# A change to a kernel

A Trainium2 kernel in Tile. Each change is traced through the code before it is run; then its result is given, and at the end why.

## The inputs

From the reference program:

~~~python
D_MODEL = 2048
BATCH = 1
SEQ = 1024
DEPTH = 1
PLE_DIM = 256
D_MIX = D_MODEL
D_GLA = D_MIX // 2
D_SB = D_MIX - D_GLA
GLA_HEADS = 4
GLA_DK = (D_GLA // 2) // GLA_HEADS
GLA_DV = D_GLA // GLA_HEADS
GLA_GATE_RANK = 16
GLA_TAU = 16.0
GLA_CHUNK = 64
SB_HEADS = 8
SB_DH = D_SB // SB_HEADS
SB_BLOCK = 128
EPS = 1e-6
GLA_QK = GLA_HEADS * GLA_DK
SPLITS = [GLA_QK, GLA_QK, D_GLA, D_GLA, GLA_GATE_RANK, D_SB, D_SB, D_SB, D_SB]
D_IN = sum(SPLITS)
kernel_name = "hybrid_gla_stickbreaking_parallel_heads"
_drawn_inputs = setup_inputs
def setup_inputs(seed: int = 0) -> dict:
    key = jax.random.key(seed)
    ks = jax.random.split(key, 12)
    f32 = jnp.float32
    x = jax.random.normal(ks[0], (BATCH, SEQ, D_MODEL), f32)
    p = jax.random.normal(ks[1], (DEPTH, BATCH, SEQ, PLE_DIM), f32)
    g_pre = 1.0 + 0.02 * jax.random.normal(ks[2], (DEPTH, D_MODEL), f32)
    w_in = jax.random.normal(ks[3], (DEPTH, D_MODEL, D_IN), f32) * D_MODEL ** -0.5
    w_a2 = jax.random.normal(ks[4], (DEPTH, GLA_GATE_RANK, GLA_QK), f32) * GLA_GATE_RANK ** -0.5
    b_a = 0.1 * jax.random.normal(ks[5], (DEPTH, GLA_QK), f32)
    g_gla_head = 1.0 + 0.02 * jax.random.normal(ks[6], (DEPTH, GLA_DV), f32)
    w_out = jax.random.normal(ks[7], (DEPTH, D_MIX, D_MODEL), f32) * D_MIX ** -0.5
    g_post = 1.0 + 0.02 * jax.random.normal(ks[8], (DEPTH, D_MODEL), f32)
    w_ple_gate = jax.random.normal(ks[9], (DEPTH, D_MODEL, D_MODEL), f32) * D_MODEL ** -0.5
    b_ple_gate = 0.02 * jax.random.normal(ks[10], (DEPTH, D_MODEL), f32)
    w_ple_proj = jax.random.normal(ks[11], (DEPTH, PLE_DIM, D_MODEL), f32) * PLE_DIM ** -0.5
    return {"x": x, "p": p, "g_pre": g_pre, "w_in": w_in, "w_a2": w_a2, "b_a": b_a,
            "g_gla_head": g_gla_head, "w_out": w_out, "g_post": g_post,
            "w_ple_gate": w_ple_gate, "b_ple_gate": b_ple_gate, "w_ple_proj": w_ple_proj}
def setup_inputs(seed=0):
    import zlib
    import numpy as np
    out = dict(_drawn_inputs(seed))
    spreads = {}
    factors = {}
    for name, (base, spread) in spreads.items():
        noise = np.random.default_rng([zlib.crc32(name.encode()), seed]).standard_normal(out[name].shape)
        drawn = base * np.exp(spread * noise) if base else spread * noise
        out[name] = __import__('jax').numpy.asarray(drawn.astype(out[name].dtype))
    for name, factor in factors.items():
        out[name] = (out[name] * factor).astype(out[name].dtype)
    return out
~~~

## The kernel

This version passes the check below. Parts that the changes do not touch are left out, as marked.

~~~python
from collections import deque
import functools
import heapq
import itertools
import numpy as np
import concourse.bass as bass
from concourse import mybir
from concourse._compat import with_exitstack
F32 = mybir.dt.float32
F32R = mybir.dt.float32r
U8 = mybir.dt.uint8
U16 = mybir.dt.uint16
QT = 256
AF = mybir.ActivationFunctionType
ALU = mybir.AluOpType
P = 128
D = 2048
T = 1024
HT = 512
KT = D // P
HALVES = (0, 1)
GLA_HEADS = 4
SB_HEADS = 8
DK = 128
TAU = 16.0
EPS = 1e-6
PLE = 256
LEVELS = (64, 32, 16, 8, 4, 2, 1)
OFF_GQ, OFF_GK, OFF_GV, OFF_GG, OFF_LR = 0, 512, 1024, 2048, 3072
OFF_SQ, OFF_SK, OFF_SV, OFF_SG = 3088, 4112, 5136, 6160
def unit_offsets():
    offs = []
    for h in range(GLA_HEADS):
        offs += [OFF_GK + P * h, OFF_GQ + P * h, OFF_GV + 2 * P * h, OFF_GV + 2 * P * h + P]
    for h in range(SB_HEADS):
        offs += [OFF_SK + P * h, OFF_SQ + P * h, OFF_SV + P * h]
    return offs
RATE_GLA = 1.0
W0, W1, WG, WO = 5, 5, (5, 5, 3), 2
RATE_SB = 0.9
W3 = 4
V_MID, V_END, VW = ("X", "X"), ("E", "E"), 3
L1, L2, PERIOD = 8, 8, 5
W = 2 * HT
KP = KT // 2
LAG = 10
RATE_BG = 0.5
RATE_TAIL = 1.1
LAST_11 = 4
PACE_QKV, PACE_TAIL = 15, 4
@with_exitstack
def layer(ctx, tc, xT, w_in, w_gate, w_lr, w_a2, b_a, g_pre, g_head, w_out, g_post,
          w_g, b_g, w_p, pT, ident, masks, sel_in, out):
    nc = tc.nc
    V, A, G, PE = nc.vector, nc.scalar, nc.gpsimd, nc.tensor
    dma = nc.sync.dma_start
    dma2 = nc.sync.dma_start
    const = ctx.enter_context(tc.tile_pool(name="const", bufs=1))
    def gap(pool, n):
        pool.tile([P, n // 4], F32, name=f"gap{len(gaps)}")
        gaps.append(n)
    gaps = []
    gap(const, 128)
    act = ctx.enter_context(tc.tile_pool(name="act", bufs=1))
    top = ctx.enter_context(tc.tile_pool(name="top", bufs=1, side="right"))
    gap(top, 224)
    w_open = tc.tile_pool(name="w", bufs=4, side="right")
    wpool = w_open.__enter__()
    dram = ctx.enter_context(tc.tile_pool(name="dram", bufs=1, space=bass.MemoryType.DRAM))
    psum = ctx.enter_context(tc.tile_pool(name="psum", bufs=1, space=bass.MemoryType.PSUM))
    serial = [0]
    def nm(base):
        serial[0] += 1
        return f"{base}_{serial[0]}"
    def ps(tag):
        bufs = {"dn": 4, "z": 2, "t": 1, "o": 1}[tag]
        return psum.tile([P, HT], F32, tag=tag, name=nm(tag), bufs=bufs)
    def load_const(ap, dt=F32):
        t = const.tile(list(ap.shape), dt, name=nm("c"))
        dma(t, ap)
        return t
    def mm(o, lhsT, rhs, start, stop):
        PE.matmul(o, lhsT, rhs, start=start, stop=stop)
    def f(t):
        return t.bitcast(F32)
    A.preload_act_table_set("natural_log_exp_and_others")
    gpre_s = const.tile(list(g_pre.shape), F32, name=nm("c"))
    G.dma_start(gpre_s, g_pre)
    gap(const, 192)
    ones_r = const.tile([P, P], F32R, name="ones_r")
    def split(hi, lo, src, eng=None):
        A.activation(hi, src, AF.Copy)
        (eng or V).tensor_tensor(lo, src, f(hi), op=ALU.subtract)
    def raw_tile():
        return wpool.tile([P, HT], F32, tag="raw", name=nm("raw"), bufs=2)
    new_raw = [raw_tile]
    turn_raw = [0]
    lo_eng = [V]
    def wload(src):
        n = src.shape[-1]
        with tc.high_priority(offset=700):
            raw = new_raw[turn_raw[0] % len(new_raw)]()
            turn_raw[0] += 1
            hi = wpool.tile([P, HT], F32R, tag="hi", name=nm("hi"))
            lo = wpool.tile([P, HT], F32R, tag="lo", name=nm("lo"))
            dma(raw[:, :n], src)
            split(hi[:, :n], lo[:, :n], raw[:, :n], lo_eng[turn_raw[0] % len(lo_eng)])
        return hi, lo
    def act_wide(hf, kp):
        return (act.tile([P, W], F32R, tag=f"h{hf}_{kp}", name=nm("ah")),
                act.tile([P, W], F32R, tag=f"l{hf}_{kp}", name=nm("al")))
    def part(t, k):
        return t[:, (k % 2) * HT:(k % 2 + 1) * HT]
    def front(t):
        return t[:, :QT]
    def back(t):
        return t[:, QT:][:, ::-1]
    def mixed(out, a, b, fn):
        fn(out[:, :QT], front(a), front(b))
        fn(out[:, QT:], back(a), back(b))
    def times(out, a, b):
        V.tensor_tensor(out, a, b, op=ALU.mult)
    def parts(pairs):
        return [tuple(part(t, i) for t in pair) for pair in pairs for i in range(2)]
    def dense(wsrc, acts, halves, evac):
        out_ps = {hf: ps("dn") for hf in halves}
        for q in range(KT // 4):
            hi, lo = wload(wsrc[q])
            for kk in range(4):
                k = 4 * q + kk
                sl = slice(kk * P, (kk + 1) * P)
                for hf in halves:
                    ah, al = acts[hf][k]
                    mm(out_ps[hf], hi[:, sl], ah, k == 0, False)
                    mm(out_ps[hf], lo[:, sl], ah, False, False)
                    mm(out_ps[hf], hi[:, sl], al, False, k == KT - 1)
                if k < KT - 1:
                    step()
        for hf in halves:
            with tc.high_priority(offset=300):
                evac(hf, out_ps[hf])
        step()
    urgent, jobs, beside = deque(), deque(), deque()
    rate = [0.0, 0.0]
    pace = [0, PACE_QKV]
    def advance(queue):
        while queue:
            if next(queue[0], None) is not None:
                return True
            queue.popleft()
        return False
    def step():
        advance(urgent)
        pace[0] += 1
        if pace[0] % pace[1] == 0:
            advance(beside)
        rate[0] += rate[1]
        while rate[0] >= 1.0:
            rate[0] -= 1.0
            advance(jobs)
    def column_sums(z, src, hi, lo):
        split(hi, lo, src)
        mm(z, ones_r, hi, True, False)
        mm(z, ones_r, lo, False, True)
    def rsqrt_mean(acc, n, dst, new):
        z = ps("z")
        column_sums(z, acc, new(F32R), new(F32R))
        a, y, t = new(), new(), new()
        V.tensor_scalar(a, z, 1.0 / n, EPS, op0=ALU.mult, op1=ALU.add)
        A.activation(y, a, AF.Ln)
        A.activation(y, y, AF.Exp, scale=-0.5)
        V.tensor_tensor(t, y, y, op=ALU.mult)
        V.tensor_tensor(t, t, a, op=ALU.mult)
        V.tensor_scalar(t, t, -0.5, 1.5, op0=ALU.mult, op1=ALU.add)
        dst = y if dst is None else dst
        V.tensor_tensor(dst, y, t, op=ALU.mult)
        return dst
    def new_rstd(hf):
        return const.tile([P, HT], F32, tag=f"rstd{hf}", name=nm("rstd"))
    rstd = {}
    def U(n):
        return [w_in[n, q] for q in range(4)]
    x_act = {hf: [None] * KT for hf in HALVES}
    pair = {}
    acc = {}
    lr_ps = {0: ps("t"), 1: ps("o")}
    first = [{hf: ps("dn") for hf in HALVES} for _ in range(2)]
    with tc.tile_pool(name="start", bufs=1) as sp:
        ones = sp.tile([P, P], F32, name="ones")
# ... lines 190 to 192 left out
        for _ in range(14):
            mm(warm[:, :P], ones, ones, True, True)
        lr_raw = sp.tile([P, KT, 16], F32, name="lr_raw")
        lr_w = sp.tile([P, KT, 32], F32, name="lr_w")
# ... lines 197 to 199 left out
        def square(hf, k, raw):
            if k == 0:
                acc[hf] = new_rstd(hf)
                A.activation(acc[hf], raw, AF.Square)
                return
            sq = sp.tile([P, HT], F32, tag=f"sq{hf}", name=nm("sq"), bufs=2)
            A.activation(sq, raw, AF.Square)
            V.tensor_tensor(acc[hf], sq, acc[hf], op=ALU.add)
        def three(n, hf, k, w):
            ah, al = x_act[hf][k]
            (hi, lo), sl = w[n], slice(k % 4 * P, (k % 4 + 1) * P)
            mm(first[n][hf], hi[:, sl], ah, k == 0, False)
            mm(first[n][hf], lo[:, sl], ah, False, False)
            mm(first[n][hf], hi[:, sl], al, False, k == KT - 1)
        for q in range(4):
            w = [wload(w_in[n, q]) for n in range(2)]
            for kk in range(4):
                k = 4 * q + kk
                for hf in HALVES:
                    raw = sp.tile([P, HT], F32, tag="xraw", name=nm("xraw"), bufs=20)
                    with tc.high_priority(offset=2000 if k == 0 and hf == 0 else 0):
                        dma(raw, part(xT[hf, k // 2], k))
                    raws[hf].append(raw)
                    if k % 2 == 0:
                        pair[hf] = act_wide(hf, k // 2)
                    ah, al = (part(t, k) for t in pair[hf])
                    x_act[hf][k] = (ah, al)
                    A.activation(ah, raw, AF.Copy, scale=gpre_s[:, k:k + 1])
                    V.scalar_tensor_tensor(al, raw, gpre_s[:, k:k + 1], f(ah), op0=ALU.mult,
                                           op1=ALU.subtract)
                    squares_left.append((hf, k, raw))
                    if len(squares_left) > LAG:
                        square(*squares_left.popleft())
                    three(0, hf, k, w)
                    if q < 3:
                        three(1, hf, k, w)
                    if (k, hf) == (1, 1):
                        dma(lr_raw, w_lr)
                        V.tensor_tensor(lr_w[:, :, :16], lr_raw,
                                        gpre_s.rearrange("p (k o) -> p k o", o=1).to_broadcast([P, KT, 16]),
                                        op=ALU.mult)
            for hf in HALVES:
                for g in range(4):
                    PE.matmul(lr_ps[hf][32 * g:32 * g + 32], lr_w[:, 4 * q + g], raws[hf][4 * q + g],
                              start=q == 0, stop=q == 3, tile_position=(0, 32 * g))
        for hf in HALVES:
            for k in range(KT - 4, KT):
                three(1, hf, k, w)
        idn, gpost_s, bg_s, ba_s, ghead_s = (load_const(a) for a in (ident, g_post, b_g, b_a, g_head))
        gap(const, 64)
        while squares_left:
            square(*squares_left.popleft())
    o_d = [[dram.tile([P, W], F32, name=f"o_d{kp}_{hf}") for kp in range(KP)] for hf in HALVES]
    og_d = [[dram.tile([P, W], F32, name=f"og_d{n}_{hf}") for n in range(KP)] for hf in HALVES]
    keep = ctx.enter_context(tc.tile_pool(name="keep", bufs=1, reuse_waits="tile"))
    with tc.tile_pool(name="att", bufs=1, reuse_waits="tile") as ap:
        BUFS = {"u": 12, "E": 2, "X": 2, "s": 2, "q": 1, "v": 1, "b": 1, "st": 2, "o": 1, "eb": 4}
        GLA_BUFS = {"a2": 1, "a2c": 2, "sg": 1, "lr": 1, "kt": 1, "o2": 1, "mask": 1}
        SB_BUFS = {"E2": 2, "s2": 2, "X2": 1}
        own = [tc.tile_pool(name="gla", bufs=1, reuse_waits="tile")]
        own.append(own[0].__enter__())
        def to_sb():
            own[0].__exit__(None, None, None)
            own[0] = tc.tile_pool(name="sb", bufs=1, reuse_waits="tile")
            own[1] = own[0].__enter__()
        def at(tag, shape=(P, HT), dt=F32):
            pool, bufs = (ap, BUFS[tag]) if tag in BUFS else (own[1], {**GLA_BUFS, **SB_BUFS}[tag])
            return pool.tile(list(shape), dt, tag=tag, name=nm(tag), bufs=bufs)
        state_tags = itertools.cycle(("st", "st", "sg"))
        eb_gap = []
        lrT = at("lr", dt=F32R)
        mask_s = at("mask", (P, 8 * QT), U8)
        dma(mask_s, masks)
        sel = at("E")
        dma(sel[:, :P + 4], sel_in)
        sel_r = at("X", (P, P), F32R)
        V.tensor_copy(sel_r, sel[:, :P])
        pick = const.tile([P, 4], F32, name="pick")
        gap(const, 224)
        V.tensor_copy(pick, sel[:, P:P + 4])
        def evac_plain(dst, scale=None, paired=True):
            def scaled(out, a, b):
                V.scalar_tensor_tensor(out, a, scale, b, op0=ALU.mult, op1=ALU.mult)
            def go(hf, p):
                dst[hf] = at("u")
                fn = times if scale is None else scaled
                if paired:
                    mixed(dst[hf], p, rstd[hf], fn)
                else:
                    fn(dst[hf], p, rstd[hf])
            return go
        def evac_turned(dst, parts):
            def go(hf, p):
                vt = at("v")
                if parts == 1:
                    mixed(vt, p, rstd[hf], times)
                    dst[hf] = at("u")
                else:
                    times(vt, p, rstd[hf])
                    dst[hf] = (at("u", dt=F32R), at("u", dt=F32R))
                urgent.append(turn(vt, dst[hf], parts))
            return go
        def turn_by_dma(src, n, mid, tag):
            pl = at(mid, (P, 2 * n), U16)
            A.activation(pl.rearrange("p (two n) -> p two n", two=2),
                         src.bitcast(U16)[:, :2 * n].rearrange("p (n two) -> p two n", two=2), AF.Copy)
            tt = at(tag, (P, 2 * n), U16)
            nc.sync.dma_start(tt.rearrange("p (c t) -> p c t", t=P), pl, transpose=True)
            return tt.rearrange("p (two c t) -> p two c t", two=2, t=P)
        def turn(vt, dst, parts):
            w = turn_by_dma(vt, HT, V_MID[parts - 1], V_END[parts - 1])
            for _ in range(VW):
                yield 1
            full = dst if parts == 1 else at("o")
            V.tensor_copy(full.bitcast(U16).rearrange("p (c t two) -> p two c t", c=4, two=2), w)
            if parts == 2:
                split(*dst, full)
            yield 1
        def view(t, start, *dims):
            return bass.AP(t.tensor, t.offset + start, [t.ap[0]] + [list(d) for d in dims])
        def keys(t, hl):
            return view(t, 0, (QT + hl, 2), (2 * hl, P // hl), (1, hl))
        def queries(t, hl):
            return view(t, hl, (QT - hl, 2), (2 * hl, P // hl), (1, hl))
        def four(t):
            return t.rearrange("p (s c t) -> p s c t", s=2, t=P)
        def ch(t, c):
            return t[:, c * P:(c + 1) * P]
        def gla(h, kp, qp, vp):
            while urgent:
                yield 1
            a2, a2h = at("a2", (P, P)), at("X", (P, P), F32R)
            dma2(a2, w_a2[:, h * P:(h + 1) * P])
            split(a2h, a2, a2)
            V.tensor_scalar(a2, a2, pick[:, 1:2], None, op0=ALU.mult)
            V.scalar_tensor_tensor(a2, f(a2h), pick[:, 0:1], a2, op0=ALU.mult, op1=ALU.add)
            a2c = [at("a2c", (P, P), F32R) for _ in HALVES]
            for hf in HALVES:
                V.tensor_scalar(a2c[hf], a2, pick[:, 2 + hf:3 + hf], None, op0=ALU.mult)
            Ss = [None]
            def decays(hf):
                lg = ps("z")
                mm(lg, a2c[hf], lrT, True, True)
                bias = ba_s[:, h:h + 1]
                b = at("b")
                V.tensor_scalar(b, lg, bias, 0.0, op0=ALU.add, op1=ALU.min)
                e = at("E")
                A.activation(e, lg, AF.Abs, bias=bias)
                A.activation(e, e, AF.Exp, scale=-1.0)
                A.activation(e, e, AF.Ln, bias=1.0)
                V.tensor_tensor(b, b, e, op=ALU.subtract)
                for c in range(4):
                    bc = ch(b, c) if c < 2 else ch(b, c)[:, ::-1]
                    V.tensor_tensor_scan(bc, bc, bc, initial=0.0, op0=ALU.add, op1=ALU.bypass)
                return b
            b = decays(0)
            for hf in HALVES:
                k, q = kp[hf], qp[hf]
                sc = at("s")
                G.memset(sc, 0.0)
                qe = at("q")
                A.activation(qe, b, AF.Exp, scale=1.0 / TAU)
                if not eb_gap:
                    eb_gap.append(gap(ap, 128))
                eb = at("eb", (P, 4))
                V.tensor_copy(eb.rearrange("p (s c) -> p s c", s=2), view(qe, P - 1, (P + 1, 2), (P, 2)))
                ke = at("E")
                V.tensor_tensor(four(ke), view(b, P - 1, (P + 1, 2), (P, 2), (0, P)), four(b), op=ALU.subtract)
                A.activation(ke, ke, AF.Exp, scale=1.0 / TAU)
                V.tensor_tensor(ke, ke, k, op=ALU.mult)
                G.tensor_tensor(qe, qe, q, op=ALU.mult)
                def factors(li, tag):
                    hl = LEVELS[li]
                    ref = view(b, hl - 1, (QT + 1, 2), (2 * hl, P // hl), (0, hl))
                    x = at(tag)
                    xk = view(x, 0, (hl, 2), (2 * hl, P // hl), (1, hl))
                    xq = x[:, QT:].rearrange("p (s n h) -> p s n h", s=2, h=hl)
                    V.tensor_tensor(xk, ref, keys(b, hl), op=ALU.subtract)
                    V.tensor_tensor(xq, queries(b, hl), ref, op=ALU.subtract)
                    A.activation(x, x, AF.Exp, scale=1.0 / TAU)
                    times(xk, xk, keys(k, hl))
                    times(xq, xq, queries(q, hl))
                    return x
                def put(li, z):
                    hl = LEVELS[li]
                    m = mask_s[:, QT * li:QT * (li + 1)]
                    V.copy_predicated(queries(sc, hl), *(t.rearrange("p (s n h) -> p s n h", s=2, h=hl)
                                                         for t in (m, z)))
                def level(li, x, z):
                    to, moving = (t.rearrange("p (s j m) -> p s j m", s=2, j=2) for t in (z, x[:, QT:]))
                    for j in range(2):
                        mm(to[:, :, j], ch(x, j), moving[:, :, j], True, True)
                    put(li, z)
                def sums(src):
                    n = src.shape[-1]
                    hi, lo = at("o2", dt=F32R), at("o", dt=F32R)
                    split(hi[:, :n], lo[:, :n], src)
                    return hi[:, :n], lo[:, :n]
                def add_up(hi, lo):
                    n = hi.shape[-1]
                    z = ps("z")
                    mm(z[:, :n], ones_r, hi, True, False)
                    mm(z[:, :n], ones_r, lo, False, True)
                    return z
                def prep_diag():
                    e = at("E")
                    V.tensor_tensor(e, k, q, op=ALU.mult)
                    return sums(e)
                def put_diag(x):
                    c4 = "p (c t) -> p c t"
                    V.copy_predicated(sc.rearrange(c4, c=4),
                                      mask_s[:, 7 * QT:7 * QT + P].rearrange(c4, c=1).to_broadcast([P, 4, P]),
                                      add_up(*x).rearrange(c4, c=4))
                def prep_one():
                    e = at("E", (P, QT))
                    e4 = e.rearrange("p (s n h) -> p s n h", s=2, h=1)
                    V.tensor_tensor(e4, queries(b, 1), keys(b, 1), op=ALU.subtract)
                    A.activation(e, e, AF.Exp, scale=1.0 / TAU)
                    times(e4, e4, keys(k, 1))
                    times(e4, e4, queries(q, 1))
                    return sums(e)
                def pair(i):
                    return [factors(li, "XEX"[i]) for li in (2 * i, 2 * i + 1)]
                def put_pair(i, xs):
                    z = ps("z")
                    for n in range(2):
                        level(2 * i + n, xs[n], z[:, QT * n:QT * (n + 1)])
                xs = pair(0)
                for _ in range(W0):
                    yield 1
                diag = prep_diag()
                for _ in range(W1):
                    yield 1
                tp = ps("t")
                for c in range(4):
                    PE.transpose(ch(tp, c), ch(ke, c), idn)
                ket = at("kt")
                A.activation(ket, tp, AF.Copy)
                put_pair(0, xs)
                put_diag(diag)
                def states(chunks):
                    ds = ps("t")
                    todo = [c for c in chunks if (hf, c) != (1, 2)]
                    for i, c in enumerate(todo):
                        for dv in range(2):
                            mm(ch(ds, 2 * i + dv), ch(ket, c), ch(vp[dv][hf], c), True, True)
                    for i, c in enumerate(todo):
                        S, d = at(next(state_tags), (P, 256)), ds[:, 256 * i:256 * i + 256]
                        if Ss[-1] is None:
                            A.activation(S, d, AF.Copy)
                        else:
                            V.scalar_tensor_tensor(S, Ss[-1], eb[:, c:c + 1], d, op0=ALU.mult, op1=ALU.add)
                        Ss.append(S)
                xs = pair(1)
                for _ in range(WG[0]):
                    yield 1
                ready, xs = xs, pair(2)
                put_pair(1, ready)
                states((0, 1))
                one = prep_one()
                for _ in range(WG[1]):
                    yield 1
                put_pair(2, xs)
                put(6, add_up(*one)[:, :QT])
                for _ in range(WG[2]):
                    yield 1
                ot = (at("o"), at("o2"))
                for pr in range(2):
                    op = ps("o").rearrange("p (v t) -> p v t", v=2)
                    for c in ((0, 1), (3, 2))[pr]:
                        S = Ss.pop(0)
                        for dv in range(2):
                            reg = ch(op[:, dv], c % 2)
                            mm(reg, ch(vp[dv][hf], c), ch(sc, c), True, S is None)
                            if S is not None:
                                mm(reg, ch(S, dv), ch(qe, c), False, True)
                    if pr == 0:
                        states((3, 2))
                    for dv in range(2):
                        A.activation((back if pr else front)(ot[dv]), op[:, dv], AF.Copy)
                    if pr == 0:
                        for _ in range(WO):
                            yield 1
                if hf == 0:
                    b = decays(1)
                sq = at("E")
                A.activation(sq, ot[0], AF.Square)
                sq2 = at("E")
                A.activation(sq2, ot[1], AF.Square)
                V.tensor_tensor(sq, sq, sq2, op=ALU.add)
                for _ in range(3):
                    yield 1
                tags = iter("XEXEX")
                r = rsqrt_mean(sq, 256, None, lambda dt=F32: at(next(tags), dt=dt))
                for dv in range(2):
                    V.scalar_tensor_tensor(ot[dv], ot[dv], ghead_s[:, dv:dv + 1], r,
                                           op0=ALU.mult, op1=ALU.mult)
                    dma2(part(o_d[hf][h], dv), ot[dv])
        def sb():
            scale = float(P) ** -0.5
            tick = [0]
            later = []
            def pause(n):
                for _ in range(n):
                    tick[0] += 1
                    while later and later[0][0] <= tick[0]:
                        heapq.heappop(later)[2]()
                    yield 1
            def at_tick(t, fn):
                heapq.heappush(later, (tick[0] + t, len(order), fn))
                order.append(0)
            order = []
            items = [(hf, pr, c0) for hf in HALVES for pr in range(2)
                     for c0 in range(HT * hf, -1, -HT)]
            for h in range(SB_HEADS):
                while h not in sb_ready or (h == 0 and urgent):
                    yield from pause(1)
                kp, qp, vp = sb_ready.pop(h)
                if h == 0:
                    to_sb()
                kh, kl, qs, carry, accum = {}, {}, {}, {}, {}
                for hf, tag in ((0, "b"), (1, "q")):
                    kh[hf] = at(tag, dt=F32R)
                    kl[hf] = at("u", dt=F32R)
                    split(kh[hf], kl[hf], kp[hf])
                    yield from pause(1)
                def query(hf, qi):
                    if (hf, qi) not in qs and qi < 4:
                        t = at("st", (P, 256), F32R)
                        split(t[:, :P], t[:, P:], ch(qp[hf], qi))
                        qs[hf, qi] = t
                    return qs.get((hf, qi))
                def scores(hf, qi, c0):
                    S = (4 * hf + qi + 1) * P
                    n = min(S, c0 + HT) - c0
                    z = ps("z")
                    t, kf = query(hf, qi), c0 // HT
                    mm(z[:, :n], t[:, :P], kh[kf][:, :n], True, False)
                    mm(z[:, :n], t[:, :P], kl[kf][:, :n], False, False)
                    mm(z[:, :n], t[:, P:], kh[kf][:, :n], False, True)
                    query(hf, qi + 1)
                    kq = at("X", (P, HT + 64))[:, :HT + 1]
                    tag = "E2" if qi % 2 else "E"
                    sg = at(tag)
                    A.activation(kq[:, :n], z[:, :n], AF.Sigmoid, scale=-scale)
                    A.activation(sg[:, :n], z[:, :n], AF.Sigmoid, scale=scale)
                    if c0 == HT * hf:
                        G.memset(kq[:, n:n + 1], 1.0)
                        for t, fill in ((kq, 1.0), (sg, 0.0)):
                            G.affine_select(out=t[:, n - P:n], in_=t[:, n - P:n],
                                            pattern=[[-1, P]], compare_op=ALU.is_gt,
                                            fill=fill, base=0, channel_multiplier=1)
                    else:
                        V.tensor_copy(kq[:, n:n + 1], carry[qi])
                    rev = kq[:, 0:n][:, ::-1]
                    V.tensor_tensor_scan(rev, rev, rev, initial=kq[:, n:n + 1],
                                         op0=ALU.mult, op1=ALU.bypass)
                    if c0 > 0:
                        carry[qi] = at("eb", (P, 4))[:, 0:1]
                        V.tensor_copy(carry[qi], kq[:, 0:1])
                    V.tensor_tensor(sg[:, :n], sg[:, :n], kq[:, 1:n + 1], op=ALU.mult)
                    return turn_by_dma(sg, n, "X2", tag), n
                def turned(out, g, parts):
                    wt = at("v")
                    to = wt.bitcast(U16).rearrange("p (i j t two) -> p two i j t", i=2, j=2, two=2)
                    n = 0
                    for j, (w, wn) in enumerate(parts):
                        m = min(2, wn // P - 2 * g)
                        if m > 0:
                            V.tensor_copy(to[:, :, :m, j], w[:, :, 2 * g:2 * g + m])
                            n = max(n, 256 * (m - 1) + P * (j + 1))
                    wh, wl = at("s", dt=F32R), at("s2", dt=F32R)
                    split(wh[:, :n], wl[:, :n], wt[:, :n])
                    out.extend((wh, wl, n))
                def values(h, vp, accum, item, g, last, w):
                    hf, pr, c0 = item
                    if hf not in accum:
                        accum[hf] = ps("ot"[hf])
                    op, (wh, wl, n) = accum[hf], w
                    for i in range(2):
                        m = min(256, n - 256 * i)
                        reg = op[:, pr * 256:pr * 256 + m]
                        c = 2 * g + i
                        vh, vl = (ch(x, c) for x in vp[c0 // HT])
                        wi = slice(256 * i, 256 * i + m)
                        begin = c0 == HT * hf and c == 0
                        mm(reg, vh, wh[:, wi], begin, False)
                        mm(reg, vl, wh[:, wi], False, False)
                        mm(reg, vh, wl[:, wi], False, last and i == 1)
                    if last and pr == 1:
                        ot = at("o")
                        o4 = ot.rearrange("p (a j t) -> p a j t", a=2, j=2)
                        a4 = op.rearrange("p (a j t) -> p a j t", a=2, j=2)
                        for j in range(2):
                            A.activation(o4[:, :, j], a4[:, :, 1 - j], AF.Copy)
                        dma2(part(o_d[hf][4 + h // 2], h), ot)
                for item in items:
                    hf, pr, c0 = item
                    rows = [scores(hf, 2 * pr, c0)]
                    yield from pause(1)
                    rows.insert(0, scores(hf, 2 * pr + 1, c0))
                    groups = rows[0][1] // 256
                    for g in range(groups):
                        w = []
                        at_tick(L1 + 2 * g, functools.partial(turned, w, g, rows))
                        at_tick(L1 + L2 + 2 * g, functools.partial(
                            values, h, vp, accum, item, g, c0 == 0 and g == groups - 1, w))
                    yield from pause(PERIOD)
            while later:
                yield from pause(1)
        sb_ready = {}
        def norm_first(hf):
            for _ in range(8 if hf == 0 else 1):
                yield 1
            tags = iter("ssEEv")
            rsqrt_mean(acc[hf], D, acc[hf], lambda dt=F32: at(next(tags), dt=dt))
            rstd[hf] = acc[hf]
            for i in range(2):
                t = heads[0][i][hf]
                times(t[:, :QT], t[:, :QT], front(rstd[hf]))
                times(t[:, QT:], t[:, QT:], back(rstd[hf]))
        def low_rank(hf):
            rows, rest = slice(64 * hf, 64 * hf + 64), slice(64 * hf + 32, 64 * hf + 64)
            t, hi, lo = at("v"), at("s", dt=F32R), at("s", dt=F32R)
            mixed(t, lr_ps[hf], rstd[hf], times)
            split(hi, lo, t)
            for _ in range(W3):
                yield 1
            z = ps("z")
            mm(z, sel_r, hi, True, False)
            mm(z, sel_r, lo, False, True)
            A.activation(lrT[rows], z[rows], AF.Copy)
            V.tensor_tensor(lrT[rest], z[rest], f(lrT[rest]), op=ALU.subtract)
        sx_d = {n: [dram.tile([P, W], F32, name=f"{n}x_d{i}") for i in range(4)] for n in ("S1", "S2", "S3", "S4")}
        def x_sums():
            def x_part(hf, k):
                t = at("u")
                dma2(t, part(xT[hf, k // 2], k))
                return t
            def keep(name, k, t):
                dma2(part(sx_d[name][k // 2], k), t)
# ... lines 641 to 659 left out
        rate[1] = RATE_GLA
        heads = [[{}, {}, {}, {}] for _ in range(GLA_HEADS)] + [[{}, {}, {}] for _ in range(SB_HEADS)]
        flat = [(h, i) for h, g in enumerate(heads) for i in range(len(g))]
        for u, (h, i) in enumerate(flat):
            dst = heads[h][i]
            if i == 1 and h < GLA_HEADS:
                ev = evac_plain(dst, float(DK) ** -0.5)
            elif i >= 2:
                ev = evac_turned(dst, 1 if h < GLA_HEADS else 2)
            else:
                ev = evac_plain(dst, paired=h < GLA_HEADS)
            if u == 5:
                beside.append(x_sums())
            if u < 2:
                for hf in HALVES:
                    with tc.high_priority(offset=1500):
                        dst[hf] = at("u")
                        for side, to in ((front, dst[hf][:, :QT]), (back, dst[hf][:, QT:])):
                            A.activation(to, side(first[u][hf]), AF.Copy, scale=1.0 if u == 0 else float(DK) ** -0.5)
                if u == 1:
                    urgent.extend(job(hf) for job in (norm_first, low_rank) for hf in HALVES)
            else:
                dense(U(u), x_act, HALVES, ev)
            if i == len(heads[h]) - 1:
                if h < GLA_HEADS:
                    jobs.append(gla(h, heads[h][0], heads[h][1], heads[h][2:]))
                else:
                    sb_ready[h - GLA_HEADS] = heads[h]
                    if h == GLA_HEADS:
                        jobs.append(sb())
                    rate[1] = RATE_SB if h > GLA_HEADS else rate[1]
        u1_d = dram.tile([P, W], F32, name="u1_d")
        c11_d = [dram.tile([P, W], F32, name=f"c11_d{i}") for i in range(4)]
        g_sets = {"S1": [], "S2": []}
        def x_set(name, hf):
            def load(k):
                t = at("u")
                dma2(t, part(sx_d[name][k // 2], k))
                return t
            ahead_2 = [load(0), load(1)]
            yield 1
            for k in range(8):
                if k % 2 == 0:
                    wides = act_wide(hf, k // 2)
                pair = tuple(part(x, k) for x in wides)
                split(*pair, ahead_2.pop(0))
                g_sets[name].append(pair)
                if k + 2 < 8:
                    ahead_2.append(load(k + 2))
                yield 1
        def small_product(a, src, evac):
            p = ps("dn")
# ... lines 712 to 725 left out
        def keep_u1(j):
            def go(p):
                if j < 6:
                    if j % 2 == 0:
                        u1_s[j // 2] = keep.tile([P, W], F32, tag="ar", name=nm("ar"), bufs=3)
                    A.activation(part(u1_s[j // 2], j), p, AF.Copy)
                    return
                u1_s[j] = at("u")
                A.activation(u1_s[j], p, AF.Copy)
                dma2(part(u1_d, j), u1_s[j])
            return go
        def keep_11(j, new):
            def go(p):
                t = new()
                V.tensor_tensor(t, p, part(u1_s[j // 2], j) if j < 6 else u1_s[j], op=ALU.add)
                dma2(part(c11_d[j // 2], j), t)
            return go
        while beside:
            advance(beside)
        rate[1], pace[1] = RATE_TAIL, PACE_TAIL
        beside.append(x_set("S2", 1))
        for j in range(8):
            small_product(x_act[0][:8], w_gate[0, 0, j], keep_u1(j))
        while beside:
            advance(beside)
        beside.append(x_set("S1", 0))
        pace[1] = 2
        order_11 = (6, 7, 0, 1, 2, 3, 4, 5)
        for j in order_11[:8 - LAST_11]:
            small_product(x_act[0][8:], w_gate[1, 0, j], keep_11(j, lambda: at("u")))
        while urgent or jobs or beside:
            advance(beside)
            advance(urgent) or advance(jobs)
        own[0].__exit__(None, None, None)
    mp = ctx.enter_context(tc.tile_pool(name="mix", bufs=1, reuse_waits="tile"))
    late = [None]
    def mt(tag, bufs, n=W, dt=F32, name=None):
        pool = keep if tag == "ar" else mp if tag in ("wr", "wh", "wl", "cw") else late[0]
        return pool.tile([P, n], dt, tag=tag, name=nm(name or tag), bufs=bufs)
    cw = {}
    def at_cw(j):
        if j % 2 == 0:
            cw[0] = mt("cw", 1)
        return part(cw[0], j)
# ... lines 770 to 772 left out
    late[0] = ctx.enter_context(tc.tile_pool(name="late", bufs=1, reuse_waits="tile", side="right"))
    if True:
        slots = [[(1, kp) for kp in range(4, 8)], [(1, kp) for kp in range(4)], [(0, kp) for kp in range(4)]]
        def drams(name, n):
            return [dram.tile([P, W], F32, name=f"{name}{i}") for i in range(n)]
        def state(which):
            return [act.tile([P, W], F32, tag=f"{which}0_{kp}", name=nm("st")) for kp in range(4, 8)]
        def to_slot(s, i, raw):
            pair = act_wide(*slots[s][i])
            split(*pair, raw)
            return pair
        spare = itertools.cycle((("ar", 3), ("ar", 3), ("ar", 3), ("cw", 1)))
        def staged(src):
            t = mt(*next(spare))
            dma2(t, src)
            return t
        def job(gen):
            jobs.append(gen)
        def drain():
            while jobs:
                advance(jobs)
        def add(dst, a, b):
            V.tensor_tensor(dst, a, b, op=ALU.add)
        def sub(dst, a, b):
            V.tensor_tensor(dst, a, b, op=ALU.subtract)
        def wload2(src):
            raw = mt("wr", 5)
            dma(raw, src)
            return raw
        def wsplit(raw):
            hi, lo = mt("wh", 3, dt=F32R), mt("wl", 3, dt=F32R)
            split(hi, lo, raw)
            return hi, lo
# ... lines 806 to 808 left out
            p = ps("dn")
# ... lines 810 to 821 left out
        def u(j):
            return part(st_u[j // 2], j)
        def v(j):
            return part(st_v[j // 2], j)
        sets = {}
        def fill(name, slot, make):
            pairs = []
            for i in range(4):
                raw = make(i)
                yield 1
                pairs.append(to_slot(slot, i, raw))
                yield 1
            sets[name], sets[name + " pairs"] = parts(pairs), pairs
        def plain(src):
            return lambda i: staged(src[i])
        def both(a, b, op):
            def make(i):
                x, y = staged(a[i]), staged(b[i])
                op(x, x, y)
                return x
            return make
# ... lines 843 to 862 left out
        def squares(hf, c):
            if hf not in squared:
                squared[hf] = mt("acc", 1)
                A.activation(squared[hf], c, AF.Square)
                return
            sq = mt("sq", 1)
            A.activation(sq, c, AF.Square)
            add(squared[hf], sq, squared[hf])
        r = {}
        def norm(hf):
            with tc.high_priority(offset=600):
# ... lines 874 to 886 left out
                V.tensor_tensor(t, s0, t, op=ALU.mult)
        def stream(hf, kp, c):
            x = staged(xT[hf, kp])
            for n in (2 * kp, 2 * kp + 1):
                V.scalar_tensor_tensor(part(c, n), part(c, n), gpost_s[:, n:n + 1], r[hf],
                                       op0=ALU.mult, op1=ALU.mult)
            add(c, c, x)
            dma2(h_d[hf][kp], c)
            yield 1
        wide = {}
        def gate(n, hf, p, other):
            key = n // 8, hf
            if n % 2 == 0:
                wide[key] = mt("ev", 3)
            z = wide[key]
            with soon():
                add(part(z, n), p, other)
            if n % 2 == 0:
                return
            finish(z, hf, n // 2)
        def finish(z, hf, kp):
            o, g = staged(o_d[hf][kp]), mt("sq", 1)
            z3 = z.rearrange("p (a t) -> p a t", a=2)
            V.tensor_tensor(z3, z3, rstd[hf].rearrange("p (o t) -> p o t", o=1).to_broadcast([P, 2, HT]),
                            op=ALU.mult)
            A.activation(g, z, AF.Silu)
            V.tensor_tensor(z, g, o, op=ALU.mult)
            dma2(og_d[hf][kp], z)
        def gates_11():
            for i in range(4):
                finish(staged(c11_d[i]), 0, i)
                yield 1
        t2_d, t3_d = drams("g2_d", 8), drams("g3_d", 8)
        dma2(st_u[3], u1_d)
        for j in range(8):
# ... lines 922 to 930 left out
            with soon():
                add(u(j), p, part(u1_s[j // 2], j) if j < 6 else u(j))
            p = product(g_sets["S1"], w1)
            with soon():
# ... lines 935 to 948 left out
        for j in range(8):
            with ahead():
                w = wsplit(wload2(t3_d[j]))
            p = product(sets["S3"], w)
            gate(j, 1, p, u(j))
            gate(8 + j, 1, p, v(j))
        drain()
        job(fill("A11", 0, plain(og_d[0])))
        for j in range(8):
            with ahead():
                w = wsplit(wload2(w_gate[1, 1, j]))
            p = product(sets["S4"], w)
            gate(8 + j, 0, p, v(j))
        drain()
        st_u, st_v = state("h"), state("l")
# ... lines 964 to 1017 left out
        def stream_1(half, slot):
            pairs = []
            for i in range(4):
                c = staged(c_d[1][4 + i]) if half else st_u[i]
                yield from stream(1, 4 * half + i, c)
                pairs.append(to_slot(slot, i, c))
                yield 1
            sets[half] = parts(pairs)
# ... lines 1026 to 1050 left out
        def load_p(hf):
            raw = staged(pT[hf])
            hi, lo = mt("sq", 1, dt=F32R, name="ph"), mt("acc", 1, dt=F32R, name="pl")
            split(hi, lo, raw)
            p_act[hf] = parts([(hi, lo)])
        turns = [(j, 1) for j in range(16)] + [(n, 0) for j in range(8) for n in (8 + j, j)]
        w_ready = {}
        def prepare(i):
            if i < len(turns) and turns[i] not in w_ready:
                with ahead():
                    wr, wh, wl = mt("pr", 2, 256), mt("ph", 2, 256, F32R), mt("pl", 2, 256, F32R)
                    dma2(wr, w_p[turns[i][0]])
                    split(wh, wl, wr)
                w_ready[turns[i]] = wh, wl
# ... lines 1065 to 1129 left out
        def make_4(i):
            a = staged(h_d[1][4 + i])
            for t in sets["pairs2"][i]:
                add(a, a, f(t))
            return a
# ... lines 1135 to 1160 left out
        for j in range(8):
            with ahead():
# ... lines 1163 to 1165 left out
                w3, w4 = wsplit(t3), wsplit(t4)
            p = product(sets["S3"], w3, embed(8 + j, 0), at=6 if j == 0 else 4)
            with soon():
                gated(8 + j, 0, p, v(j))
# ... lines 1170 to 1173 left out
def units(w):
    n = w.shape[1] // P
    w = w.reshape(4, 4, P, n, P)
    return np.ascontiguousarray(w.transpose(3, 0, 2, 1, 4)).reshape(n, 4, P, 4 * P)
def quarters(w):
    w = w.reshape(2, 8, P, 2, 8, P)
    return np.ascontiguousarray(w.transpose(0, 3, 4, 2, 1, 5)).reshape(2, 2, 8, P, 8 * P)
def columns(v):
    return np.ascontiguousarray(v.reshape(-1, P).T)
def kernel(x, p, g_pre, w_in, w_a2, b_a, g_gla_head, w_out, g_post, w_ple_gate, b_ple_gate,
# ... lines 1184 to 1187 left out
    def c(a):
        return np.ascontiguousarray(np.asarray(a))
    def tokens(a):
        k = a.shape[1] // P
        return c(a.T.reshape(k // 2, 2, P, 2, HT).transpose(3, 0, 2, 1, 4)).reshape(2, k // 2, P, W)
# ... lines 1193 to 1202 left out
        hi = (j % (2 * hl) >= hl).nonzero()[0]
# ... lines 1204 to 1227 left out
    args = {n: nc.dram_tensor(n, a.shape, mybir.dt.from_np(a.dtype), kind="ExternalInput").ap()
            for n, a in ins.items()}
    out = nc.dram_tensor("out", (2, KP, P, W), F32, kind="ExternalOutput").ap()
# ... lines 1231 to 1237 left out
~~~

## The check

Each version is built for the chip and then run in the instruction-level simulator with its race detector on. The run must end, and the outputs must be finite and agree with the reference within bounds. A version can fail by a data race, a semaphore race, a deadlock, NaN or inf, wrong values, a read of memory that it has not written, or a refusal by the build. The simulator fills memory that was never written with NaN and refuses most reads of bytes that still belong to an earlier tile. Tile gives a tile its slot at its first write; tiles of one tag take their slots in the order in which the code first writes them, while other ready work may be reordered; a deadlock over slots is found when the kernel is built.

## Change 1, to the kernel above

~~~diff
--- before.py
+++ after.py
@@ -36,7 +36,7 @@
         offs += [OFF_SK + P * h, OFF_SQ + P * h, OFF_SV + P * h]
     return offs
 RATE_GLA = 1.0
-W0, W1, WG, WO = 5, 5, (5, 5, 3), 2
+W1, WG, WO, W2 = 10, (5, 5, 3), 2, 4
 RATE_SB = 0.9
 W3 = 4
 V_MID, V_END, VW = ("X", "X"), ("E", "E"), 3
@@ -325,9 +325,10 @@
             return t.rearrange("p (s c t) -> p s c t", s=2, t=P)
         def ch(t, c):
             return t[:, c * P:(c + 1) * P]
-        def gla(h, kp, qp, vp):
-            while urgent:
-                yield 1
+        gate = {}
+        def gates(h):
+            if h == GLA_HEADS:
+                return
             a2, a2h = at("a2", (P, P)), at("X", (P, P), F32R)
             dma2(a2, w_a2[:, h * P:(h + 1) * P])
             split(a2h, a2, a2)
@@ -336,6 +337,13 @@
             a2c = [at("a2c", (P, P), F32R) for _ in HALVES]
             for hf in HALVES:
                 V.tensor_scalar(a2c[hf], a2, pick[:, 2 + hf:3 + hf], None, op0=ALU.mult)
+            gate[h] = a2c
+        def gla(h, kp, qp, vp):
+            while urgent:
+                yield 1
+            if h == 0:
+                gates(0)
+            a2c = gate[h]
             Ss = [None]
             def decays(hf):
                 lg = ps("z")
@@ -425,9 +433,6 @@
                     for n in range(2):
                         level(2 * i + n, xs[n], z[:, QT * n:QT * (n + 1)])
                 xs = pair(0)
-                for _ in range(W0):
-                    yield 1
-                diag = prep_diag()
                 for _ in range(W1):
                     yield 1
                 tp = ps("t")
@@ -436,7 +441,6 @@
                 ket = at("kt")
                 A.activation(ket, tp, AF.Copy)
                 put_pair(0, xs)
-                put_diag(diag)
                 def states(chunks):
                     ds = ps("t")
                     todo = [c for c in chunks if (hf, c) != (1, 2)]
@@ -451,11 +455,13 @@
                             V.scalar_tensor_tensor(S, Ss[-1], eb[:, c:c + 1], d, op0=ALU.mult, op1=ALU.add)
                         Ss.append(S)
                 xs = pair(1)
+                diag = prep_diag()
                 for _ in range(WG[0]):
                     yield 1
                 ready, xs = xs, pair(2)
                 put_pair(1, ready)
                 states((0, 1))
+                put_diag(diag)
                 one = prep_one()
                 for _ in range(WG[1]):
                     yield 1
@@ -482,12 +488,14 @@
                             yield 1
                 if hf == 0:
                     b = decays(1)
+                else:
+                    gates(h + 1)
                 sq = at("E")
                 A.activation(sq, ot[0], AF.Square)
                 sq2 = at("E")
                 A.activation(sq2, ot[1], AF.Square)
                 V.tensor_tensor(sq, sq, sq2, op=ALU.add)
-                for _ in range(3):
+                for _ in range(W2):
                     yield 1
                 tags = iter("XEXEX")
                 r = rsqrt_mean(sq, 256, None, lambda dt=F32: at(next(tags), dt=dt))
~~~

### Trace

1. The diff, hunk by hunk.
 - Constants: `W0` goes, `W1` is 10, `W2 = 4` is new.
 - `gla` is cut: a new dict `gate` and a function `gates(h)` hold the making of `a2`, `a2h`, `a2c` (tags "a2" 1 buffer, "X" 2, "a2c" 2). `gla` calls `gates(0)` when `h == 0` and reads `gate[h]`.
 - `prep_diag` (tags "E", "o2", "o") moves from before `W1` to after `pair(1)`.
 - `put_diag` (a "z" bank, `sc`) moves from after `put_pair(0)` to after `states((0, 1))`.
 - `gates(h + 1)` is added for `hf == 1` before `sq`.
 - Three pauses before `rsqrt_mean` become four.

2. Names. `gate[0]` is filled by `gates(0)` after `while urgent`, as the tiles were before; `gate[1..3]` by the previous head's second half; `gates(4)` returns at `if h == GLA_HEADS`. `jobs` runs one generator at a time from its front, so head h ends before head h+1 reads the dict. A later `def gate(n, hf, p, other)` rebinds the same name in `layer`, but `while urgent or jobs or beside` has drained every `gla` by then. No use of `W0` is printed any more.

3. Could `gates(h + 1)` overwrite `a2c` still in use? Two slots, two tiles per head. `a2c[0]` is read in `decays(0)`, `a2c[1]` in `decays(1)`, which is called at the end of `hf == 0`. Both reads precede the new writes by a whole half. `a2` is last read by the old `a2c` multiplies. Operands are unchanged: SBUF on VectorE and ScalarE. It closes.

4. Does diag survive its new lifetime? `sums` writes hi in "o2" and lo in "o", one slot each. The next users in `gla` are those of `prep_one`, called after `put_diag(diag)`. The bank "z" has two slots and each product is consumed by the following `copy_predicated`. The values: `put_diag` used to sit between levels 0-1 and 2-6, and is now after levels 2-3; the level writes go to query/key pairs of different positions, while the sum of k·q belongs to the diagonal. The mask's making is partly left out, so its bits are not read here.

5. Tag "E" is the hard place. `pair(i)` uses `"XEX"[i]` for both tiles, so `pair(1)` takes both "E" slots. `prep_diag` then asks for a third "E" before `put_pair(1)` has released one. Is that a cycle? The e tile waits for the matmuls of `level(2, ...)`. Those need the `pair(1)` tiles and a "z" bank; none needs e, diag or `pair(2)`. The e write simply waits while other ready work passes it. The transposing turns, which take "E" while `pair(1)` holds both, already need that kind of order. It closes for `gla` alone.

6. With a turn in between there is a possible danger. `turn` takes its "E" tile `tt`, yields three times, then for `parts == 2` takes `full = at("o")`. If `tt` came before `pair(1)` and `full` after diag's lo, then `tt` would wait for `full`, `full` for diag's lo to be released, and lo for e, which follows `pair(1)` in tag "E". So the step numbers are counted.

7. Counting. `dense` makes 15 + 1 = 16 steps, and the last comes after evacuation. Number the step after unit 3 as 1; unit n ends at step 16(n − 3). A turn's first `next` happens at that last step and it needs four advances, so the two turns of a unit ending at s run at s..s+3 and s+4..s+7, and `urgent` is empty at s+8.
 A half now has 10 + 5 + 5 + 3 + 2 + 4 = 29 yields, a head 58. Unit 3's turns run 0..7, so head 0 starts at step 8 and yields 8..65. Head 1 is added after 64, and waits for unit 7's turns until 72. Heads 2 and 3 start at 136 and 200; each previous head has ended (at 130 and 194).

8. Head 3 and the only `parts == 2` turn that can meet it: unit 18 ends at step 240. First half: steps 200..228. Second half: `pair(0)` at 229, ten yields 229..238, then at step 239 `put_pair(0)`, `pair(1)` and `prep_diag`. The first turn takes `tt` at 240 and `full` at 243, the second at 244 and 247. So `pair(1)` and diag come one step before `tt`. The chain of step 6 needs `pair(1)` at 240..242 or 244..246, and is missed. Unit 21's turns come at 288, after head 3 ends at 258.

9. Is the order that does occur free of cycles? "E": pair1a, pair1b, e, tt0, tt1, then `prep_one`'s tile. "o": diag lo, full0, one lo, full1. At 244 `put_pair(1)` frees both `pair(1)` tiles, e is made, lo and hi follow, `put_diag` frees "o", full0 frees tt0, `prep_one` gets its slot, and `put(6, ...)` at 249 frees "o" for full1. "X": mid0, mid1, then `pair(2)`; mid0 and mid1 are freed by transposes into tt0 and tt1, which need only `put_pair(1)` and e. `put_pair(1)` does not wait for `pair(2)`. No cycle.

10. Value turns of heads 1 to 3 (`parts == 1`) write `dst` in "u", not "o". The third unit of the next head turns at 48 while `pair(1)` is at 47: the same order, without "o". The fourth turns from 64; `sq` and `sq2` are traced at 62 and `rsqrt_mean` at 66. "E": sq, sq2, tt0, lo, y: sq2 frees tt0, tt0's copy at 67 goes to "u" and frees lo, then sq frees y. That copy needs a "u" slot; the running head's k and q were last read in `prep_one` at 52. `x_sums` also uses "u" and is partly left out.

11. "X" at that end: a2h (62), mid0 (64), hi (66), a, t. a2h is released by `V.scalar_tensor_tensor(a2, f(a2h), ...)`, which waits only for the load of `a2`. It closes. The moved DMA reads an input and nobody writes `w_a2`. PSUM tags are not enlarged; no new SBUF tile is added.

12. Weighing. Nothing certain was found. The riskiest new access is diag's "E" tile behind both tiles of `pair(1)`; the line that closes it is `put_pair(1, ready)`, which does not need diag; the ten yields of `W1` put `pair(1)` one step before unit 18's turn. A miscount by one step could mean a deadlock at the build, so that remains the main risk. The forecast is that the version passes.

Verdict before the run: it passes the check (chance of passing: 80 in 100).

### Result

The version deadlocked.

~~~text
DeadlockException: Deadlock detected!
Tile E_1011_5285 (needed by I-5286, InstDmaTransposeAnt from kernel.py::307) is waiting for a slot of tag 'E' of pool 'att' (bufs=2); all of that tag's slots are held by E_971_5106, E_990_5205.
Tile v_1013_5294 (needed by I-5295, InstTensorCopy from kernel.py::577) is waiting for a slot of tag 'v' of pool 'att' (bufs=1); all of that tag's slots are held by v_1007_5279.
Tile X_1027_5352 (needed by I-5353, InstActivation from kernel.py::304) is waiting for a slot of tag 'X' of pool 'att' (bufs=2); all of that tag's slots are held by X_1010_5283, X_1023_5335.
Tile st_1065_5519 (needed by I-5520, InstActivation from kernel.py::92) is waiting for a slot of tag 'st' of pool 'att' (bufs=2); all of that tag's slots are held by st_1052_5472, st_1053_5478.
Tile z_1051_5471 (needed by I-5475, InstMatmult from kernel.py::83) is waiting for a slot of tag 'z' of pool 'psum' (bufs=2); all of that tag's slots are held by z_1022_5331, z_1029_5356.
Tile dn_1134_5859 (needed by I-5867, InstMatmult from kernel.py::83) is waiting for a slot of tag 'dn' of pool 'psum' (bufs=4); all of that tag's slots are held by dn_1016_5301, dn_1017_5302, dn_1075_5578, dn_1076_5579.
Tile hi_1203_6144 (needed by I-6147, InstActivation from kernel.py::92) is waiting for a slot of tag 'hi' of pool 'w' (bufs=4); all of that tag's slots are held by hi_1137_5862, hi_1148_5920, hi_1167_6012, hi_1177_6063.
Tile raw_1239_6314 (needed by I-6317, InstDMACopy from kernel.py::106) is waiting for a slot of tag 'raw' of pool 'w' (bufs=2); all of that tag's slots are held by raw_1202_6143, raw_1213_6204.
If the tiles on a line above must be live at the same time, raise bufs= for their tag or give some of them another tag.
  line 1239, in kernel: with tile.TileContext(nc) as tc:
~~~

## Trying a fix

The cycle lies in `sb`, after the last `gla`. Copy 577 in `turned` needs `v_1013`; its only slot is held by `v_1007`, unit 21's second value tile. That tile's turn needs `X_1027`. `X_1010` waits for `E_1011`; the other holder, `X_1023`, is a later `kq` whose `sg` follows `E_1011` in tag "E". The "E" slots hold `E_971` and `E_990`, transposed weights that `turned` must still read. `W2 = 4` gives 29 yields a half, so head 3 ends at step 258 instead of 256. The fourth item's copies then fall at 286 and 288; unit 21 evacuates before step 288's jobs. Two steps earlier they are traced at 284 and 286, before `v_1007`. The repair must restore 56 yields per head. Cutting `W2` leaves the moved diagonal, the ten-yield `W1` and early gates intact.

~~~diff
--- before.py
+++ after.py
@@ -37,5 +37,5 @@
     return offs
 RATE_GLA = 1.0
-W1, WG, WO, W2 = 10, (5, 5, 3), 2, 4
+W1, WG, WO, W2 = 10, (5, 5, 3), 2, 3
 RATE_SB = 0.9
 W3 = 4
~~~

Head 3 ends at 256 and `sb` regains its passing phase throughout. The risk is in `gla`: `pair(1)` and diag now come at 238, still before `tt` at 240. At 243 `full` follows diag's lo, which `put_diag` frees without `full`; `tt` gets a slot from `put_pair(1)`. The second turn waits for `pair(2)`, released at 248 without that turn. Tile counts stay as they are, so passing is likely; left-out users of tag "u" are the remaining doubt. Chance of passing: 87 in 100.

The patched version passed the check.

The run confirms that `W2 = 3` cures the deadlock for the check; nothing was run on a chip. It does not show the step numbers directly. It gives up the fourth pause before `rsqrt_mean`. "The repair must restore 56 yields per head" is too strong: any phase that keeps the copies out of this order would avoid this cycle. The slots shared by `turn` and `sb` stay as tight as before, so another change of yields can close the cycle again.

## Why change 1 failed

The case turns on this rule from the check: tiles of one tag are first written in code order. A ready instruction elsewhere may pass a waiting one, but a tile cannot pass an earlier tile of its own tag. Here that order is fixed by two counts, the unit steps of `dense` and the ticks of `sb`. At rate 1.0 each step gives one tick, and the step at which the last `gla` ends sets the offset between the two.

Before the change a head took 56 yields, and `sb` began at step 256. The last `turned` of the fourth item, `(1, 0, 0)`, then came before unit 21's evacuation, and its even row's "E" tile needed nothing from the turn that followed. No dependency in the code kept those two apart; the phase alone did. The patched version has the same count again.

On a chip. The build stops while the instructions are being ordered, so no program exists and nothing reaches a chip.

The trace in hindsight. Step 8 went wrong. "Unit 21's turns come at 288, after head 3 ends at 258" treats the end of `gla` as the end of the danger. It had the number that matters: at 258 `jobs` moves on to `sb()`, which shares "E", "X" and "v" with `turn`.

No step visited `sb`, although the diff moves its start. Step 6 followed such a chain but only in `gla`. The printed `at_tick(L1 + 2 * g, ...)` and the one buffer behind `wt = at("v")` were there to be counted.

Step 12 was therefore wrong that the riskiest access is diag's "E" tile. The patched version keeps that tile where the change put it, and passes. Steps 2 and 3 stand: the patched version keeps `gate` and the early `a2c` as well.

To carry over. When a change alters the number of yields in a generator, recompute when the generators queued behind it start. Trace their shared-tag slot requests against the fixed steps of the other queues, since two ticks of phase can close a cycle.
